# A change to a kernel

A Trainium2 kernel in raw Bass. Each change is traced through the code before it is run; then its result is given, and at the end why.

## The inputs

From the reference program:

~~~python
D_MODEL = 1024
BATCH = 1
SEQ = 512
DEPTH = 1
CHUNK = 64
Q_BLOCK = 128
ROPE_THETA = 10000.0
EPS = 1e-6
GN_EPS = 1e-5
NEG_BIG = -1e30
A_HEADS = 8
A_HEAD_DIM = 64
IDX_HEADS = 8
IDX_DIM = 64
TOPK_MAX = 256
A_WIDTH = A_HEADS * A_HEAD_DIM
R_HEADS = 4
R_QK_DIM = 128
R_V_DIM = 256
R_WIDTH = R_HEADS * R_V_DIM
D_FF = 2816
PLE_DIM = 256
IN_SPLITS = (
    A_HEADS * A_HEAD_DIM,
    A_HEAD_DIM,
    A_HEAD_DIM,
    IDX_HEADS * IDX_DIM,
    IDX_DIM,
    IDX_HEADS,
    R_HEADS * R_QK_DIM,
    R_HEADS * R_QK_DIM,
    R_HEADS * R_V_DIM,
    R_HEADS * R_V_DIM,
    D_MODEL,
    D_MODEL,
)
IN_WIDTH = sum(IN_SPLITS)
N_MIXERS = 4
NORM_EPS = 1e-6
GLA_HEADS = 4
GLA_DK = D_MODEL // 2
GLA_DV = D_MODEL
GLA_RANK = 16
GLA_TAU = 16.0
GLA_CHUNK = 64
GLA_IN = 2 * GLA_DK + 2 * GLA_DV + GLA_RANK
RWKV_HEAD = 64
RWKV_HEADS = D_MODEL // RWKV_HEAD
RWKV_DECAY_RANK = 64
RWKV_A_RANK = 64
RWKV_GATE_RANK = 128
RWKV_GN_EPS = 64e-5
RWKV_SHIFT_MIXES = 6
SB_HEADS = 16
def setup_inputs(seed=0):
    out = dict(first_inputs(seed))
    for name, value in second_inputs(seed + 1).items():
        if name != "x":
            out[name + "_2"] = value
    return out
def setup_inputs(seed=0):
    import zlib
    import numpy as np
    out = dict(_drawn_inputs(seed))
    spreads = {}
    factors = {'ffn1_norm': 3.48,
     'ret_gn': 4.979,
     'ffn2_norm': 3.613,
     'ple_norm': 31.231,
     'l0_gla_out_norm_2': 5.097,
     'l0_norm2_2': 4.155,
     'l0_ffn_conv_b_2': 4.284,
     'final_norm_2': 8.376}
    for name, (base, spread) in spreads.items():
        noise = np.random.default_rng([zlib.crc32(name.encode()), seed]).standard_normal(out[name].shape)
        drawn = base * np.exp(spread * noise) if base else spread * noise
        out[name] = jnp.asarray(drawn.astype(out[name].dtype))
    for name, factor in factors.items():
        out[name] = (out[name] * factor).astype(out[name].dtype)
    return out
~~~

## The kernel

This version passes the check below. Parts that the changes do not touch are left out, as marked.

~~~python
from contextlib import ExitStack
import numpy as np
import concourse.bass as bass
from concourse import mybir
F32 = mybir.dt.float32
F32R = mybir.dt.float32r
I32 = mybir.dt.int32
ALU = mybir.AluOpType
ACT = mybir.ActivationFunctionType
AX_X = mybir.AxisListType.X
P = 128
S = 512
# ... lines 13 to 20 left out
A_HEADS, A_DIM = 8, 64
# ... lines 22 to 24 left out
G_HEADS, G_DK, G_DV, G_RANK, G_TAU = 4, 128, 256, 16, 16.0
# ... lines 26 to 29 left out
TAKEN = -3.0e38
# ... lines 31 to 63 left out
       ("rv", 1),
       ("rq", 2), ("rscore", 1), ("topk", 3, 5),
       ("rk", 2), ("index", 2, 2), ("ry", 1), ("rsq", 1), ("topk", 3, 6),
       ("rg", 2, 0), ("rsum", 1), ("rot", "rq", 2), ("topk", 3, 7),
       ("rg", 2, 1), ("rfin", 1), ("rot", "rk", 2),
       ("rv", 2), ("index", 2, 3), ("topk", 2, 0), ("rlo", 1),
       ("rq", 3), ("rscore", 2), ("index", 1, 0), ("topk", 2, 1),
       ("rk", 3), ("ry", 2), ("rsq", 2), ("index", 1, 1), ("topk", 2, 2), ("topk", 2, 3),
       ("rg", 3, 0), ("index", 1, 2),
       ("rg", 3, 1), ("rsum", 2), ("rot", "rq", 3), ("topk", 2, 4), ("index", 1, 3), ("rfin", 2),
       ("rot", "rk", 3), ("topk", 2, 5),
       ("aq", 0),
       ("rv", 3), ("rot", "aq", 0), ("topk", 2, 6), ("rlo", 2),
       ("aq", 1), ("rscore", 3), ("topk", 2, 7),
       ("aq", 2), ("ry", 3), ("rsq", 3), ("rot", "aq", 1), ("topk", 1, 0),
       ("aq", 3), ("rsum", 3), ("rot", "aq", 2), ("rfin", 3),
       ("gb", 0), ("gate", "gb", 0), ("rot", "aq", 3), ("rlo", 3), ("gate", "ga", 0), ("topk", 1, 1),
       ("ga", 0), ("logits", 3), ("topk", 1, 2), ("topk", 1, 3), ("topk", 1, 4),
       ("wb", 0), ("logits", 0), ("topk", 1, 5), ("probs", 3),
       ("gb", 1), ("attend", 3), ("gate", "gb", 1),
       ("wb", 1), ("logits", 2), ("topk", 1, 6), ("topk", 1, 7), ("probs", 0),
       ("gb", 2), ("attend", 0), ("gate", "gb", 2), ("probs", 2),
       ("wb", 2), ("attend", 2), ("logits", 1), ("probs", 1),
       ("gb", 3), ("attend", 1), ("gate", "gb", 3),
       ("wb", 3),
       ("wa", 0), ("mg", 0), ("ga", 1), ("gate", "ga", 1), ("mg", 1), ("ga", 2), ("gate", "ga", 2), ("wa", 2), ("mg", 2),
       ("ga", 3), ("gate", "ga", 3), ("mg", 3)]
for _m in range(4, KD):
# ... lines 92 to 98 stand in the diff
       ("gsc", 3), ("gt", 1), ("gr", 2), ("gkv", 3), ("gr", 3), ("gout", 3), ("gn", 2), ("gt", 2), ("gt", 3),
       ("gr", 4), ("res", 3), ("gr", 5), ("gn", 3), ("gt", 4), ("gt", 5), ("gr", 6), ("gt", 6), ("gr", 7),
       ("gt", 7)]
GLA += [("gwout", m) for m in range(KD)]
PROJECTS = {"avw": (1, 1), "rv": (2, 2), "rg": (1, 1), "kk": (1, 1), "iq": (1, 1), "rq": (1, 1), "rk": (1, 1),
            "aq": (1, 1), "attend": (0, 1), "wa": (1, 2), "ga": (1, 1), "gb": (1, 1), "wb": (1, 1), "wout": (1, 1),
            "pgate": (1, 1), "pproj": (1, 4), "gva": (3, 4), "alpha": (0, 4), "gk": (1, 1), "gq": (1, 1),
            "gv": (2, 2), "gr": (1, 1), "gout": (0, 2), "gwout": (1, 1)}
GATES = ("rg", "ga", "gb", "pgate", "gr")
ROPE = ("kk", "iq", "aq", "rq", "rk")
class Plan:
    def __init__(self):
        self.slabs = self.tiles = self.mids = 0
        self.release = []
        self.width = []
        self.first = {}
    def up(self, name):
        self.first[name] = (self.slabs, self.tiles)
        for _ in range(2 * KF):
            self.tiles += 1
            self.release.append(("tile", self.tiles))
            self.width.append(SLAB)
        self.slabs += 2 * KF
    def down(self, name):
        self.first[name] = (self.slabs, self.tiles)
        for _ in range(KD):
            self.tiles += 1
            for s in range(DOWN_SLABS - 1):
# ... lines 127 to 132 left out
    def steps(self, name, steps):
        self.first[name] = (self.slabs, self.tiles)
        for step in steps:
# ... lines 136 to 138 left out
            for i in range(slabs):
                self.release.append(("tile", self.tiles))
                self.width.append({"avw": KD * AVW, "gva": min(3, KD - 3 * i) * GVA}.get(step[0], SLAB))
            self.slabs += slabs
def layer_program(nc, A, out):
# ... lines 144 to 150 left out
    plan.steps("gla", GLA)
# ... lines 152 to 154 left out
    with ExitStack() as ctx:
# ... lines 156 to 165 left out
        tmp = sb("tmp", [P, 6, S])
# ... lines 167 to 169 left out
        ones = sb("ones", [P, P])
        cols = sb("cols", [P, NCOLS])
        consts = sb("consts", [P, NCONST])
        eps = sb("eps", [P, 2])
        rstd_tok = sb("rstd_tok", [P, NT])
        small = sb("small", [P, 176])
        gate_t, up_t, sq = tmp[:, 0:2, :], tmp[:, 2:4, :], tmp[:, 4:6, :]
# ... lines 177 to 180 left out
        neg_max, row_sum, row_max, row_inv = (small[:, c:c + 16] for c in (16, 32, 64, 80))
        v_mean = small[:, 56:64]
        top8 = small[:, 168:176]
        head_sq, head_root, head_x, head_rstd = (small[:, c:c + 16] for c in (96, 112, 128, 144))
        ident = consts[:, C_ID:C_ID + P]
        gain_sq, tok_root = small[:, 40:48], small[:, 24:32]
# ... lines 187 to 189 left out
        with ExitStack() as region:
            yr_hi = sb("yr_hi", [P, KD, S], F32R, region)
            yr_lo = sb("yr_lo", [P, KD, S], F32R, region)
            with ExitStack() as inner:
# ... lines 194 to 196 left out
                bias = sb("bias", [P, NT * (NT + 1) // 2 * P], F32, inner)
# ... lines 198 to 215 left out
        with ExitStack() as region:
            gy_hi = sb("gy_hi", [P, KD, S], F32R, region)
            gy_lo = sb("gy_lo", [P, KD, S], F32R, region)
            gcum = sb("gcum", [P, G_HEADS, S], F32, region)
# ... lines 220 to 224 left out
            with ExitStack() as inner:
# ... lines 226 to 230 left out
                gsc = sb("gsc", [P, NT, P], F32, inner)
                gst = sb("gst", [P, 7, G_DV], F32, inner)
                go = sb("go", [P, G_HEADS, NT, G_DV], F32, inner)
# ... lines 234 to 314 left out
        al_ln = sem("al_ln")
        al_ready = sem("al_ready")
        gd_ready = sem("gd_ready")
# ... lines 318 to 332 left out
        gate_steps = [s[1:] if s[0] == "gate" else s for s in MIX + PLE_STEPS + GLA if s[0] in ("rg", "gate", "pgate", "gr")]
# ... lines 334 to 336 left out
                split_steps += [(s, 0), (s, 1)]
            elif s[0] in ("attend", "mg"):
                split_steps += [(s, 0)]
        split_steps += [(("gt", c), 0) for c in range(KD)]
        made_steps = [s for s in split_steps if s[0][0] != "attend"]
        lo_steps = [s for s in split_steps if s[0][0] != "rlo"]
        index_units = {b: A_HEADS * i for i, b in enumerate((3, 2, 1))}
        logit_steps = [s for s in MIX if s[0] == "logits"]
        attend_steps = [s for s in MIX if s[0] == "attend"]
        pt_base = {}
        for s in attend_steps:
            pt_base[s] = sum(2 * (t[1] + 1) for t in attend_steps[:attend_steps.index(s)])
        FFNS = 3
        def nth(steps, step):
            return steps.index(step)
        def gates_before(step):
            before = {"rg": 1, "ga": 1, "gb": 1, "pgate": 2, "gr": 2}[step[0]]
            return before * KF + nth(gate_steps, step)
        tmp_flat = tmp.rearrange("p a b -> p (a b)")
        z_gate, z_up = tmp_flat[:, 0:S + 2], tmp_flat[:, S + 2:2 * S + 4]
        y_gate = [tmp_flat[:, 2 * S + 4:3 * S + 4], tmp_flat[:, 3 * S + 4:4 * S + 4]]
        y_up, conv_v = tmp_flat[:, 4 * S + 4:5 * S + 4], side[:, 0, :]
        TABLES = [(C_INV_A, 0.25, cos_a, None), (C_INV_A, 0.0, sin_a, C_SGN_A),
                  (C_INV_R, 0.25, up_t[:, 0, :], None), (C_INV_R, 0.0, up_t[:, 1, :], C_SGN_R)]
        GATES_FFN = [0, KF + nth(gate_steps, ("pgate", 0)), 2 * KF + len(gate_steps)]
        bias_at = {0: 0, 1: P, 2: 3 * P, 3: 6 * P}
        wts_at = {0: 0, 1: 4 * P, 2: 7 * P, 3: 9 * P}
        probs_at = {3: 0, 0: 8 * S, 2: 0, 1: 6 * S}
# ... lines 365 to 370 stand in the diff
        def blk(b):
            return slice(b * P, (b + 1) * P)
        def load_count(n):
            return 16 * (n // RING + 1)
        block = ctx.enter_context(nc.Block())
        @block.sync
        def _(sp):
            def load(n, src):
                if n >= RING:
                    sp.wait_ge(lo_ready, n - RING + 1)
                sp.dma_start(w_raw[:, n % RING, 0:plan.width[n]], src).then_inc(raw_loaded[n % RING], 16)
            def load_up(name, w, first=0):
                n0 = plan.first[name][0]
                with sp.Fori(first // RING, 2 * KF // RING) as i:
                    for j in range(RING):
                        sp.wait_ge(lo_ready, i * RING + (n0 + j - RING + 1))
                        sp.dma_start(w_raw[:, (n0 + j) % RING, :], w[i * RING + j]).then_inc(raw_loaded[(n0 + j) % RING], 16)
            def load_down(name, w):
                n0 = plan.first[name][0]
                with sp.Fori(0, 2) as i:
                    for j in range(4 * DOWN_SLABS):
                        width, at = plan.width[n0 + j], (j % DOWN_SLABS) * SLAB
                        sp.wait_ge(lo_ready, i * (4 * DOWN_SLABS) + (n0 + j - RING + 1))
                        sp.dma_start(w_raw[:, (n0 + j) % RING, 0:width],
                                     w[i * 4 + j // DOWN_SLABS][:, at:at + width]).then_inc(raw_loaded[(n0 + j) % RING], 16)
            load(0, A["w_up1"][0])
            sp.dma_start(cols[:, :], A["vectors"]).then_inc(vec_loaded, 16)
            for c in range(KD):
# ... lines 399 to 459 left out
        def _(pool):
            pool.memset(ones[:, :], 1.0).then_inc(consts_set, 1)
            pool.memset(eps[:, 0:1], NORM_EPS).then_inc(consts_set, 1)
            pool.memset(eps[:, 1:2], GN_EPS).then_inc(consts_set, 1)
            def lo_part(slot, width, count):
                pool.wait_ge(hi_ready, count)
                for at in range(0, width, SLAB // 2):
                    part = slice(at, min(at + SLAB // 2, width))
                    ins = pool.tensor_tensor(w_lo[:, slot, part], w_raw[:, slot, part], w_hi[:, slot, part].bitcast(F32), ALU.subtract)
# ... lines 469 to 481 left out
            def rotate(of):
# ... lines 483 to 496 left out
                pool.tensor_tensor(dst, dst, y, ALU.add).then_inc(rope_ready, 1)
# ... lines 498 to 502 left out
            for step in MIX:
# ... lines 504 to 507 left out
                if step[0] == "rv":
                    for i in range(2):
                        pool.wait_ge(mean_ready, 2 * step[1] + i + 1)
                        part, mean = rv[:, step[1] % 2, 2 * i:2 * i + 2, :], v_mean[:, 4 * (step[1] % 2) + 2 * i:4 * (step[1] % 2) + 2 * i + 2]
                        pool.tensor_tensor(part, part, mean.unsqueeze(2).to_broadcast([P, 2, R_V]), ALU.add).then_inc(rv_ready, 1)
                if step[0] == "rlo":
                    for half in range(2):
                        pool.wait_ge(split_hi, nth(split_steps, (step, half)) + 1)
                        c = 2 * step[1] + half
                        pool.tensor_tensor(yr_lo[:, c, :], y_sq[:, half, :], yr_hi[:, c, :].bitcast(F32), ALU.subtract).then_inc(yr_ready, 1)
# ... lines 518 to 531 left out
        def _(act):
# ... lines 533 to 547 left out
            def norm_chunk(k, c, gain, tile=None):
                if tile is not None:
                    act.wait_ge(tile_freed, tile + 1)
                if gain is not None:
                    act.activation(u_hi[:, c, :], h[:, c, :], ACT.Copy, scale=gain).then_inc(u_hi_ready, 1)
# ... lines 553 to 556 left out
            def root_tok(stat):
                act.wait_ge(stat_done, stat)
                act.activation(tok_root[:, 0:NT], aux[:, 0, 0:NT], ACT.Sqrt, bias=eps[:, 0:1], scale=1.0 / D).then_inc(root_ready, 1)
            def root(k):
                act.wait_ge(stat_done, k + 1)
                act.activation(sq[:, 1, :], aux[:, 0, :], ACT.Sqrt, bias=eps[:, 0:1], scale=1.0 / D).then_inc(root_ready, 1)
# ... lines 563 to 582 left out
            def conv_up(f, name):
# ... lines 584 to 586 left out
                def last_tap(part, dst, i2, p):
                    act.wait_ge(tile_freed, i2 * 2 + (t0 + 2 * p + part + 1))
                    act.activation(dst, (z_gate, z_up)[part][:, 2:2 + S], ACT.Identity, scale=conv_col("conv_w2", i2, p, part),
                                   bias=conv_col("conv_b", i2, p, part)).then_inc(conv_tap, 1)
# ... lines 591 to 615 left out
            def ffn_down(name, k, gain):
                n0, t0 = plan.first[name]
                for m in range(KD):
                    if m < KD - 1:
                        split_slabs(n0 + DOWN_SLABS * (m + 1) + RING)
                    if name == "down3" and m == KD - 1:
                        act.wait_ge(sq_ready, SQ[6] + len(POOL_OUT))
                        for c in POOL_OUT:
                            act.activation(h[:, c, :], h[:, c, :], ACT.Copy, scale=col("final_norm_2", c)).then_inc(gained, 1)
                        act.activation(small[:, 4:5], eps[:, 0:1], ACT.Sqrt)
# ... lines 626 to 636 left out
            def table(i):
                dst, scale = TABLES[i][2:]
                act.wait_ge(angle_ready, i + 1)
                act.activation(dst, gate_t[:, 1, :], ACT.Sin, scale=1.0 if scale is None else consts[:, scale:scale + 1]).then_inc(table_ready, 1)
# ... lines 641 to 647 left out
            for c in range(KD):
                act.wait_ge(x_loaded[c], 16)
                act.activation(u_hi[:, c, :], h[:, c, :], ACT.Copy, scale=col("ffn1_norm", c)).then_inc(u_hi_ready, 1)
# ... lines 651 to 662 left out
            for step in MIX:
# ... lines 664 to 675 left out
                elif kind == "index":
                    nk = (step[1] + 1) * P
                    for hd in range(2 * step[2], 2 * step[2] + 2):
# ... lines 679 to 682 left out
                        act.activation(sq[:, j % 2, 0:nk], aux[:, 2 + j % 2, 0:nk], ACT.Relu, scale=A_DIM ** -0.5).then_inc(idx_relu, 1)
# ... lines 684 to 689 left out
                elif kind == "rsum":
                    act.wait_ge(var_ready, step[1] + 1)
                    act.activation(y_sq[:, 1, :], y_sq[:, 0, :], ACT.Sqrt).then_inc(root_ready, 1)
# ... lines 693 to 695 left out
                elif kind == "logits":
                    b, i = step[1], nth(logit_steps, step)
                    act.wait_ge(neg_ready, i + 1)
                    for hd in range(A_HEADS):
                        act.activation(probs_of(b, hd), probs_of(b, hd), ACT.Exp, bias=neg_max[:, 8 * (i % 2) + hd:8 * (i % 2) + hd + 1],
                                       accum_out=row_sum[:, 8 * (i % 2) + hd:8 * (i % 2) + hd + 1]).then_inc(exp_done, 1)
                elif kind == "attend":
# ... lines 703 to 708 left out
                    act.activation(ya_hi[:, :, blk(b)], tmp[:, 0, :].rearrange("p (c q) -> p c q", c=4), ACT.Copy).then_inc(split_hi, 1)
# ... lines 710 to 721 left out
                act.activation(sq[:, m % 2, :], h[:, m, :], ACT.Square).then_inc(sq_ready, 1)
            def gla_hi(c):
                if c < KD - 1:
                    act.wait_ge(u_used, c + 1)
                act.wait_ge(h_updated, c + 1)
                act.activation(u_hi[:, c, :], h[:, c, :], ACT.Copy, scale=small[:, 48 + c:49 + c]).then_inc(u_hi_ready, 1)
            for step in PLE_STEPS:
                n, t = plan.first[step]
                if step[0] == "pgate":
                    m = step[1]
                    if m == KD - 1:
                        for c in range(KD - 1):
                            gla_hi(c)
                    else:
                        split_slabs(n + PROJECTS["pgate"][0] + RING)
                    act.wait_ge(tile_freed, t + 1)
                    if m >= 2:
                        act.wait_ge(h_updated, m - 1)
                    act.activation(aux[:, 2 + m % 2, :], gate_t[:, m % 2, :], ACT.Sigmoid).then_inc(gate_act, 1)
                    if 2 <= m < KD - 1:
                        if m > 2:
                            gla_square(m - 1)
                    elif m == KD - 1:
                        gla_square(KD - 2)
                elif step[1] == 1:
                    gla_square(0)
                    gla_square(1)
                split_slabs(n + PROJECTS[step[0]][0] + RING)
# ... lines 750 to 755 stand in the diff
                kind = step[0]
                n, t = plan.first[step]
                if kind in GATES:
                    split_slabs(n + PROJECTS[kind][0] + RING)
# ... lines 760 to 775 stand in the diff
                    act.activation(gate_t[:, 1, :], gcum[:, r, :], ACT.Exp, scale=-1.0 / G_TAU).then_inc(ge_ready, 1)
                    act.wait_ge(gd_ready, r + 1)
                    act.activation(up_t[:, 0, :], up_t[:, 0, :], ACT.Exp, scale=1.0 / G_TAU).then_inc(ge_ready, 1)
                elif kind == "gsc":
                    r = step[1]
                    act.wait_ge(gke_done, r + 1)
                    if r:
                        act.wait_ge(gkv_done, 7 * r)
                    act.activation(gket[:, :, :], aux[:, 3, :].rearrange("p (a b) -> p a b", a=NT), ACT.Copy).then_inc(gke_ready, 1)
                elif kind == "gout":
                    r = step[1]
                    for tt in range(NT):
                        act.wait_ge(tile_freed, t + tt // 2 + 1)
                        if NT * r + tt >= 2:
                            act.wait_ge(go_sq, NT * r + tt - 1)
                        act.activation(sq[:, tt % 2, 0:G_DV], go[:, r, tt, :], ACT.Square,
                                       accum_out=head_sq[:, NT * r + tt:NT * r + tt + 1]).then_inc(go_sq, 1)
                    act.wait_ge(go_sq, NT * (r + 1))
                    act.activation(head_root[:, NT * r:NT * (r + 1)], head_sq[:, NT * r:NT * (r + 1)], ACT.Sqrt,
                                   bias=eps[:, 0:1], scale=1.0 / G_DV).then_inc(root_ready, 1)
                elif kind == "gr":
                    act.wait_ge(tile_freed, t + 1)
                    act.activation(gkq[:, step[1] % 2, :], gkq[:, step[1] % 2, :], ACT.Silu).then_inc(gate_act, 1)
                elif kind == "gt":
                    split_to_hi(step, 0, gy_hi[:, step[1], :], up_t[:, step[1] % 2, :])
                elif kind == "gwout":
                    norm_chunk(5, step[1], col("l0_norm2", step[1]), t)
                split_slabs(n + PROJECTS.get(kind, (0, 0))[0] + RING)
# ... lines 804 to 807 left out
            act.activation(small[:, 0:NT], aux[:, :, 0], ACT.Sqrt, bias=eps[:, 0:1], scale=1.0 / D).then_inc(root_ready, 1)
# ... lines 809 to 811 left out
        def _(dve):
            step_no = [0]
            def link(ins):
                step_no[0] += 1
                ins.then_inc(dve_step, 1)
                dve.wait_ge(dve_step, step_no[0])
# ... lines 818 to 825 left out
            def u_lo_chunk(k, c, gain):
                dve.wait_ge(u_hi_ready, KD * k + c + 1)
                dve.scalar_tensor_tensor(u_lo[:, c, :], h[:, c, :], gain, u_hi[:, c, :].bitcast(F32),
                                         ALU.mult, ALU.subtract).then_inc(u_ready, 1)
            def add_squares(total, e, first):
                if first:
                    dve.tensor_copy(total[:, :], sq[:, e % 2, :]).then_inc(sq_added, 1)
                else:
                    dve.wait_ge(sq_added, e)
                    dve.tensor_tensor(total[:, :], total[:, :], sq[:, e % 2, :], ALU.add).then_inc(sq_added, 1)
            def inverse_root(dst, ms, scale, epsilon, x, root):
                link(dve.tensor_scalar(x, ms, scale, epsilon, ALU.mult, ALU.add))
                return newton(dst, x, root)
            def newton(dst, x, root):
                link(dve.reciprocal(root, root))
                link(dve.tensor_tensor(x, x, root, ALU.mult))
                link(dve.tensor_tensor(x, x, root, ALU.mult))
                link(dve.tensor_scalar(x, x, -0.5, 1.5, ALU.mult, ALU.add))
# ... lines 844 to 851 left out
            def rstd_by_token(roots, count, k):
                dve.wait_ge(root_ready, roots)
                link(inverse_root(tok_out[:, 0:NT], aux[:, 0, 0:NT], 1.0 / D, NORM_EPS, tok_ms[:, 0:NT], tok_root[:, 0:NT]))
# ... lines 855 to 859 left out
            def ffn_up(f, name):
                t0 = plan.first[name][1]
                with dve.Fori(0, KF // 2) as i:
                    for b in range(2):
# ... lines 864 to 871 left out
                        dve.tensor_tensor(hid_lo[:, i * 2 + b, :], up_t[:, b, :], hid_hi[:, i * 2 + b, :].bitcast(F32),
                                          ALU.subtract).then_inc(hid_ready, 1)
            def conv_up(f, name):
# ... lines 875 to 885 left out
                def taps(part, y, i2, p):
                    z, c = (z_gate, z_up)[part], 2 * p + part
                    dve.wait_ge(conv_tap, i2 * 2 + (c + 1))
                    dve.scalar_tensor_tensor(y, z[:, 1:1 + S], conv_col("conv_w1", i2, p, part), y, ALU.mult, ALU.add).then_inc(conv_step, 1)
                    dve.wait_ge(conv_step, i2 * 2 + (c + 1))
                    dve.scalar_tensor_tensor(y, z[:, 0:S], conv_col("conv_w0", i2, p, part), y, ALU.mult, ALU.add).then_inc(conv_done, 1)
# ... lines 892 to 897 left out
                def hidden_lo(i2, p):
                    dve.wait_ge(prod_hi, i2 + (f * KF + p + 1))
                    dve.tensor_tensor(hid_lo[:, i2 + p, :], conv_v, hid_hi[:, i2 + p, :].bitcast(F32), ALU.subtract).then_inc(hid_ready, 1)
# ... lines 901 to 917 left out
            def table(i):
# ... lines 919 to 925 left out
                link(dve.tensor_scalar(angle, gate_t[:, 0, :].bitcast(I32), consts[:, inv:inv + 1], None, ALU.mult))
                link(dve.tensor_scalar(turns.bitcast(I32), angle, 1.0 / TWO_PI, quarter, ALU.mult, ALU.add))
                link(dve.tensor_copy(turns, turns.bitcast(I32)))
                for part in (PI_A, PI_B, PI_C):
                    link(dve.scalar_tensor_tensor(angle, turns, -part, angle, ALU.mult, ALU.add))
                link(dve.tensor_scalar(angle, angle, quarter * TWO_PI, PI_MAX, ALU.add, ALU.min))
                dve.tensor_scalar(angle, angle, -PI_MAX, None, ALU.max).then_inc(angle_ready, 1)
            def ffn_down(name, k, gain, half):
                t0 = plan.first[name][1]
                for m in range(KD):
                    dve.wait_ge(tile_done, t0 + m + 1)
                    dve.scalar_tensor_tensor(h[:, m, :], acc[:, (t0 + m) % BANKS, :], half, h[:, m, :],
                                             ALU.mult, ALU.add).then_inc(tile_freed, 1)
# ... lines 939 to 942 left out
            def lo_part(step, half, dst, src, hi):
                dve.wait_ge(split_hi, nth(split_steps, (step, half)) + 1)
                dve.tensor_tensor(dst, src, hi.bitcast(F32), ALU.subtract).then_inc(split_ready, 1)
# ... lines 946 to 956 left out
            link(dve.tensor_copy(sin_r[:, :], up_t[:, 1, :]))
            for step in MIX:
# ... lines 959 to 965 left out
                elif kind == "avt":
                    dve.wait_ge(avt_done, 1)
                    link(dve.tensor_copy(avt[:, :, :], aux[:, 3, 0:NT * AVW].rearrange("p (a b) -> p a b", a=NT)))
                    dve.tensor_scalar(avt[:, :, A_DIM:AVW], avt[:, :, A_DIM:AVW], A_HEADS ** -0.5, None, ALU.mult).then_inc(avt_ready, 1)
                    dve.wait_ge(avt_ready, 1)
                elif kind == "rv":
                    v = rv[:, step[1] % 2, :, :]
                    for i in range(2):
# ... lines 974 to 979 left out
                        link(dve.reduce_sum(mean, part, AX_X))
# ... lines 981 to 991 left out
                elif kind == "index":
                    b = step[1]
                    nk = (b + 1) * P
                    score = bias[:, bias_at[b]:bias_at[b] + nk]
                    for hd in range(2 * step[2], 2 * step[2] + 2):
# ... lines 997 to 1001 left out
                        else:
                            dve.wait_ge(idx_added, j)
                            dve.scalar_tensor_tensor(score, sq[:, j % 2, 0:nk], w, score, ALU.mult, ALU.add).then_inc(idx_added, 1)
                elif kind == "topk":
                    b = step[1]
                    nk = (b + 1) * P
                    score = bias[:, bias_at[b]:bias_at[b] + nk]
                    if step[2] == 0:
                        dve.wait_ge(idx_added, index_units[b] + A_HEADS)
                        link(dve.memset(score[0:CHUNK, nk - CHUNK:nk], NEG_BIG))
                    for _ in range(TOPK // 8 // TOPK_STEPS):
                        link(dve.max(top8, score))
                        link(dve.match_replace(score, top8, score, TAKEN))
                    if step[2] == TOPK_STEPS - 1:
                        link(dve.tensor_scalar(score, score, TAKEN, NEG_BIG, ALU.not_equal, ALU.mult))
# ... lines 1017 to 1023 left out
                elif kind == "rsq":
                    dve.wait_ge(ry_sq, 2 * step[1] + 2)
                    dve.tensor_tensor(ssum[:, :], y_sq[:, 0, :], y_sq[:, 1, :], ALU.add).then_inc(ry_sum, 1)
                elif kind == "rsum":
                    dve.wait_ge(stat_done, 3 + step[1])
                    dve.tensor_scalar(y_sq[:, 0, :], aux[:, 2, :], 1.0 / R_V, GN_EPS, ALU.mult, ALU.add).then_inc(var_ready, 1)
                elif kind == "rfin":
                    r = step[1]
                    dve.wait_ge(root_ready, 3 + r)
                    link(newton(ssum[:, :], y_sq[:, 0, :], y_sq[:, 1, :]))
# ... lines 1034 to 1040 left out
                elif kind == "logits":
                    b, i = step[1], nth(logit_steps, step)
                    nk = (b + 1) * P
                    if b == 0:
                        link(dve.memset(bias[:, 0:P], 0.0))
                        link(dve.memset(bias[0:CHUNK, CHUNK:P], NEG_BIG))
# ... lines 1047 to 1049 left out
                    for hd in range(A_HEADS):
                        j = A_HEADS * i + hd
                        dve.wait_ge(lg_done, j + 1)
                        dve.tensor_tensor_reduce(out=probs_of(b, hd), in0=aux[:, 2 + j % 2, 0:nk], in1=bias[:, bias_at[b]:bias_at[b] + nk],
                                                 scale=A_DIM ** -0.5, scalar=TAKEN, op0=ALU.add, op1=ALU.max,
# ... lines 1055 to 1057 left out
                elif kind == "probs":
# ... lines 1059 to 1062 left out
                    link(dve.reciprocal(row_inv[:, at:at + 8], row_sum[:, at:at + 8]))
                    for hd in range(A_HEADS):
                        dve.tensor_scalar(probs_of(b, hd), probs_of(b, hd), row_inv[:, at + hd:at + hd + 1], None, ALU.mult).then_inc(p_ready, 1)
                elif kind == "attend":
                    b = step[1]
                    dve.tensor_copy(tmp[:, 0, :], bank).then_inc(tile_freed, 1)
                    dve.wait_ge(tile_freed, t + 1)
                    lo_part(step, 0, ya_lo[:, :, blk(b)], tmp[:, 0, :].rearrange("p (c q) -> p c q", c=4), ya_hi[:, :, blk(b)])
# ... lines 1071 to 1079 left out
                elif kind == "mg":
# ... lines 1081 to 1084 left out
                    link(dve.tensor_tensor(x, x, up_t[:, 0, :], ALU.mult))
                    dve.tensor_tensor(x, x, branch_b[m % 4], ALU.add).then_inc(split_in, 1)
                    lo_part(step, 0, mg_lo[:, m, :], x, mg_hi[:, m, :])
                elif kind == "wout":
                    m = step[1]
                    dve.tensor_tensor(h[:, m, :], bank, h[:, m, :], ALU.add).then_inc(tile_freed, 1)
# ... lines 1091 to 1094 left out
            link(dve.tensor_tensor(small[:, 48:48 + KD], cols[:, COL["final_norm"]:COL["final_norm"] + KD],
                                   cols[:, COL["l0_norm1"]:COL["l0_norm1"] + KD], ALU.mult))
            link(dve.tensor_tensor(gain_sq, cols[:, COL["final_norm"]:COL["final_norm"] + KD],
                                   cols[:, COL["final_norm"]:COL["final_norm"] + KD], ALU.mult))
            for c in range(2):
                dve.wait_ge(p_split, c + 1)
                dve.wait_ge(plain_copied, c + 1)
                dve.tensor_tensor(p_lo[:, c, :], aux[:, 2 + c, :], p_hi[:, c, :].bitcast(F32), ALU.subtract).then_inc(hid_ready, 1)
            rstd_by_token(8, 4, 3)
            def ple_add(m):
                dve.wait_ge(gate_act, gates_before(("pgate", m)) + 1)
                gate = aux[:, 2 + m % 2, :]
                link(dve.tensor_tensor(gate, gate, proj[:, m, :], ALU.mult))
                dve.tensor_tensor(h[:, m, :], h[:, m, :], gate, ALU.add).then_inc(h_updated, 1)
            def gla_lo(c):
                dve.wait_ge(u_hi_ready, KD * 4 + c + 1)
                dve.scalar_tensor_tensor(u_lo[:, c, :], h[:, c, :], small[:, 48 + c:49 + c], u_hi[:, c, :].bitcast(F32),
                                         ALU.mult, ALU.subtract).then_inc(u_ready, 1)
            def ple_squares(m):
# ... lines 1114 to 1117 left out
                else:
                    dve.wait_ge(sq_added, SQ[4] + m)
                    total, total2 = (ssum[:, :], ssum2) if m == KD - 1 else (aux[:, 0, :], aux[:, 1, :])
                    dve.tensor_tensor(total, aux[:, 0, :], sq[:, m % 2, :], ALU.add)
                    dve.scalar_tensor_tensor(total2, sq[:, m % 2, :], gain_sq[:, m:m + 1], aux[:, 1, :], ALU.mult, ALU.add).then_inc(sq_added, 1)
# ... lines 1123 to 1153 left out
            link(dve.tensor_scalar(a_tok, aux[:, 0, 0:NT], 1.0 / D, NORM_EPS, ALU.mult, ALU.add))
            link(dve.tensor_scalar(small[:, 12:12 + NT], a_tok, NORM_EPS, None, ALU.mult))
            dve.scalar_tensor_tensor(x_tok, aux[:, 0, NT:2 * NT], 1.0 / D, small[:, 12:12 + NT], ALU.mult, ALU.add).then_inc(ms2_ready, 1)
            dve.wait_ge(root_ready, 10)
            link(newton(tok_out, tok_ms, tok_root))
            link(dve.tensor_copy(rstd_tok[:, :], tok_out[:, 0:NT]))
            keep = ssum
            for step in GLA:
                kind = step[0]
                n, t = plan.first[step]
                bank = acc[:, t % BANKS, :]
                if kind in PROJECTS:
                    dve.wait_ge(tile_done, t + 1)
                if kind == "gva":
                    for tt in range(NT):
                        bank = acc[:, (t + tt) % BANKS, :]
                        if tt == 2:
                            spread_diag(0, tok_out[:, 0:NT])
                            spread_diag(1, tok_out[:, NT:2 * NT]).then_inc(diag_ready, 1)
                        dve.wait_ge(tile_done, t + tt + 1)
                        dve.tensor_scalar(alow_k[:, tt, :], bank[:, G_DV:GVA], rstd_tok[:, tt:tt + 1], None, ALU.mult)
                        dve.tensor_scalar(gvt[:, 0, tt, :], bank[:, 0:G_DV], rstd_tok[:, tt:tt + 1], None, ALU.mult).then_inc(tile_freed, 1)
                    dve.wait_ge(alow_turned, 1)
                    dve.tensor_copy(alow_t[0:G_RANK, :], aux[0:G_RANK, 3, :]).then_inc(alow_ready, 1)
                    dve.wait_ge(rstd_spread, 3)
                    link(dve.tensor_copy(rstd[:, :], aux[:, 1, :]))
                    dve.tensor_copy(gres, aux[:, 2, :]).then_inc(rstd_ready, 1)
                    dve.wait_ge(rstd_ready, 5)
                    link(dve.memset(keep[:, :], 1.0))
                    link(dve.memset(keep[:, 0:S:CHUNK], 0.0))
                elif kind == "alpha":
                    for c in range(G_HEADS):
                        dve.wait_ge(tile_done, t + c + 1)
# ... lines 1187 to 1196 stand in the diff
                elif kind in ("gk", "gq"):
                    dve.tensor_tensor(gkq[:, 1 if kind == "gq" else 0, :], bank, rstd[:, :], ALU.mult).then_inc(tile_freed, 1)
                elif kind == "gv":
                    for i in range(2):
                        dve.wait_ge(tile_done, t + i + 1)
                        dve.tensor_tensor(gvt[:, step[1] % 2, 2 * i:2 * i + 2, :], acc[:, (t + i) % BANKS, :].rearrange("p (a b) -> p a b", a=2),
                                          rstd_tok[:, 2 * i:2 * i + 2].unsqueeze(2).to_broadcast([P, 2, G_DV]), ALU.mult).then_inc(tile_freed, 1)
# ... lines 1204 to 1210 stand in the diff
                    dve.wait_ge(ge_ready, 3 * r + 2)
                    dve.scalar_tensor_tensor(gqd[:, :], gkq[:, 1, :], G_DK ** -0.5, gate_t[:, 0, :], ALU.mult, ALU.mult)
                    dve.tensor_tensor(gki[:, :], gkq[:, 0, :], gate_t[:, 1, :], ALU.mult)
                    dve.wait_ge(ge_ready, 3 * r + 3)
                    dve.tensor_tensor(up_t[:, 1, :], gkq[:, 0, :], up_t[:, 0, :], ALU.mult).then_inc(gqk_ready, 1)
                elif kind == "gsc":
                    r = step[1]
                    dve.wait_ge(gs_done, r + 1)
                    for e in range(2):
                        rows = slice(e * CHUNK, (e + 1) * CHUNK)
                        link(dve.tensor_scalar(gsc[rows, :, rows], aux[rows, 2, 0:NT * CHUNK].rearrange("p (a b) -> p a b", a=NT),
                                               -SCORE_MAX, SCORE_MAX, ALU.max, ALU.min))
                        ins = dve.tensor_tensor(gsc[rows, :, rows], gsc[rows, :, rows], consts[rows, C_MASK:C_MASK + CHUNK].unsqueeze(1).to_broadcast([CHUNK, NT, CHUNK]), ALU.mult)
                    ins.then_inc(gsc_ready, 1)
                elif kind == "gkv":
                    r = step[1]
                    for n in range(7):
                        kv = state_bank(n)
                        dve.wait_ge(gkv_done, 7 * r + (4 if n < 4 else 7))
                        if n == 0:
                            dve.tensor_copy(gst[:, 0, :], kv).then_inc(gst_ready, 1)
                        else:
                            end = n * CHUNK + CHUNK - 1
                            dve.wait_ge(gst_ready, 7 * r + n)
                            dve.scalar_tensor_tensor(gst[:, n, :], gst[:, n - 1, :], gate_t[:, 0, end:end + 1], kv, ALU.mult, ALU.add).then_inc(gst_ready, 1)
                elif kind == "gout":
                    r = step[1]
                    for i in range(2):
                        dve.wait_ge(tile_done, t + i + 1)
                        dve.tensor_copy(go[:, r, 2 * i:2 * i + 2, :], acc[:, (t + i) % BANKS, :].rearrange("p (a b) -> p a b", a=2)).then_inc(tile_freed, 1)
                elif kind == "gn":
# ... lines 1242 to 1244 left out
                    link(inverse_root(head_rstd[:, four], head_sq[:, four], 1.0 / G_DV, NORM_EPS, head_x[:, four], head_root[:, four]))
                    for tt in range(NT):
                        ins = dve.tensor_scalar(go[:, r, tt, :], go[:, r, tt, :], head_rstd[:, NT * r + tt:NT * r + tt + 1], None, ALU.mult)
                    ins.then_inc(gon_ready, 1)
                elif kind == "gr":
                    if step[1] == 0:
                        dve.wait_ge(gqk_ready, G_HEADS)
# ... lines 1252 to 1259 left out
                elif kind == "gwout":
                    m = step[1]
                    dve.tensor_tensor(h[:, m, :], bank, h[:, m, :], ALU.add).then_inc(tile_freed, 1)
# ... lines 1263 to 1267 left out
            link(dve.tensor_scalar(small[:, 8:8 + NT], aux[:, :, 0], 1.0 / D, NORM_EPS, ALU.mult, ALU.add))
            link(newton(rstd_tok[:, :], small[:, 8:8 + NT], small[:, 0:NT]))
# ... lines 1270 to 1276 left out
        def _(pe):
# ... lines 1278 to 1292 left out
            def sums(k):
                pe.wait_ge(sq_added, SQ[k + 1])
                claim(0)
                if k in SPREAD:
                    for i, total in enumerate((ssum, ssum2) if k == 4 else (ssum,)):
                        for tt in range(NT):
                            last = pe.matmul(aux[:, 0, i * NT + tt:i * NT + tt + 1], total[:, blk(tt)], ones[:, 0:1], start=True, stop=True)
                else:
                    last = pe.matmul(aux[:, 0, :], ones[:, :], ssum[:, :], start=True, stop=True)
# ... lines 1302 to 1304 left out
            def spread(k):
                pe.wait_ge(diag_ready, SPREAD.index(k) + 1)
                for i in range(2 if k == 4 else 1):
                    last = pe.matmul(aux[:, 1 + i, :], ones[:, :], sq[:, i, :], start=True, stop=True)
# ... lines 1309 to 1324 left out
            def final_sums():
                pe.wait_ge(sq_added, SQ[7] - 1)
                for tt in range(NT):
                    pe.matmul(aux[:, tt, 0:1], ssum[:, blk(tt)], ones[:, 0:1], start=True, stop=False)
                pe.wait_ge(sq_ready, SQ[7])
                for tt in range(NT):
                    last = pe.matmul(aux[:, tt, 0:1], sq[:, (SQ[7] - 1) % 2, blk(tt)], ones[:, 0:1], start=False, stop=True)
# ... lines 1332 to 1334 left out
                for i in range(2):
                    pe.matmul(acc[:, i, :], ones[:, :], diag, start=True, stop=True).then_inc(out_spread, 1)
# ... lines 1337 to 1384 left out
            for step in MIX:
# ... lines 1386 to 1443 left out
                elif kind == "rsum":
# ... lines 1445 to 1447 left out
                    pe.matmul(aux[:, 2, :], ones[:, :], ssum[:, :], start=True, stop=True).then_inc(stat_done, 1)
# ... lines 1449 to 1487 left out
                    fm_tile(t, [(n, b) for b in range(KD)], yr_hi, yr_lo)
                elif kind == "wout":
                    fm_tile(t, [(n, b) for b in range(KD)], mg_hi, mg_lo,
                            (lambda c: (split_ready, nth(lo_steps, (("mg", c), 0)) + 1)) if step[1] == 0 else None)
            ffn_up(2, "up2")
            ffn_down(1, "down2")
            for step in PLE_STEPS:
                n, t = plan.first[step]
                if step[0] == "pgate":
                    fm_tile(t, [(n, b) for b in range(KD)], u_hi, u_lo, (lambda c: (u_ready, KD * 3 + c + 1)) if step[1] == 0 else None,
                            (lambda: spread(3)) if step[1] == 1 else None, u_used if step[1] == KD - 1 else None)
                    if step[1] == 0:
                        sums(3)
                else:
                    pe.wait_ge(hid_ready, 2 * KF + 2)
                    for i in range(4):
                        fm_tile(t + i, [(n, 2 * i), (n, 2 * i + 1)], p_hi, p_lo)
            def turn_alow():
                pe.wait_ge(tile_freed, plan.first[("gva", 0)][1] + NT)
                for tt in range(NT):
                    last = pe.transpose(aux[0:G_RANK, 3, blk(tt)], alow_k[:, tt, :], ident)
                last.then_inc(alow_turned, 1)
                free_when[3] = (alow_ready, 1)
                spread(4)
            for step in GLA:
                kind = step[0]
                n, t = plan.first[step]
                if kind == "gva":
# ... lines 1516 to 1522 stand in the diff
                                free_bank(t + tt)
                            o = acc[:, (t + tt) % BANKS, 0:GVA]
                            if tt == 0:
                                pe.wait_ge(u_ready, KD * 4 + k + 1)
                            pe.matmul(o, u_lo[:, k, blk(tt)], w_hi[:, slot, columns], start=k == 0, stop=False)
                            pe.matmul(o, u_hi[:, k, blk(tt)], w_lo[:, slot, columns], start=False, stop=False)
                            last = pe.matmul(o, u_hi[:, k, blk(tt)], w_hi[:, slot, columns], start=False, stop=k == KD - 1)
                            if k == KD - 1:
                                last.then_inc(tile_done, 1)
                elif kind == "alpha":
                    pe.wait_ge(alow_ready, 1)
                    pe.wait_ge(ple_loaded, 32)
                    for c in range(G_HEADS):
                        free_bank(t + c)
                        pe.matmul(acc[:, (t + c) % BANKS, :], walpha[0:G_RANK, blk(c)], alow_t[0:G_RANK, :], start=True, stop=True).then_inc(tile_done, 1)
                elif kind == "gv":
                    token_tiles(t, n, G_DV, 2, 4)
                elif kind in ("gk", "gq", "gr"):
                    fm_tile(t, [(n, b) for b in range(KD)], u_hi, u_lo, None, turn_alow if step == ("gk", 0) else None)
                elif kind == "gsc":
                    r = step[1]
                    pe.wait_ge(gqk_ready, r + 1)
                    claim(3)
                    for tt in range(NT):
                        last = pe.transpose(aux[:, 3, blk(tt)], up_t[:, 1, blk(tt)], ident)
                    last.then_inc(gke_done, 1)
                    free_when[3] = (gke_ready, r + 1)
                    claim(2)
# ... lines 1551 to 1556 left out
                elif kind == "gkv":
                    r = step[1]
                    pe.wait_ge(gke_ready, r + 1)
                    pe.wait_ge(tile_freed, plan.first[("gv", r)][1] + 2 if r else plan.first[("gva", 0)][1] + NT)
# ... lines 1561 to 1567 left out
                elif kind == "gout":
                    r = step[1]
                    pe.wait_ge(gsc_ready, r + 1)
                    for tt in range(NT):
# ... lines 1572 to 1574 left out
                        last = pe.matmul(o, gsc[:, tt, :], gvt[:, r % 2, tt, :], start=True, stop=True)
# ... lines 1576 to 1583 left out
                elif kind == "gt":
# ... lines 1585 to 1587 left out
                    for tt in range(NT):
                        last = pe.transpose(aux[:, 2 + c % 2, blk(tt)], go[:, c // 2, tt, blk(c % 2)], ident)
# ... lines 1590 to 1622 left out
def kernel(**inputs):
# ... lines 1624 to 1639 left out
    for step in MIX:
# ... lines 1641 to 1650 left out
    gq, gk, gv, gr, glow = (g_in[:, i:j] for i, j in ((0, 512), (512, 1024), (1024, 2048), (2048, 3072), (3072, 3088)))
    gt = {"gq": _blocks(gq), "gk": _blocks(gk), "gr": _blocks(gr), "gwout": _blocks(a["l0_gla_w_out_2"])}
    gla = []
    for step in GLA:
        if step[0] == "gv":
            gla += list(_halves(gv[:, step[1] * G_DV:(step[1] + 1) * G_DV]))
        elif step[0] in gt:
# ... lines 1658 to 1670 left out
    arrays = {
# ... lines 1672 to 1684 left out
        "w_gva": _moving(np.concatenate([gv[:, 0:G_DV], glow], 1)),
# ... lines 1686 to 1700 left out
~~~

## The check

Each version is built for the chip and then run in the instruction-level simulator with its race detector on. The run must end, and the outputs must be finite and agree with the reference within bounds. A version can fail by a data race, a semaphore race, a deadlock, NaN or inf, wrong values, a read of memory that it has not written, or a refusal by the build. The simulator fills memory that was never written with NaN and refuses most reads of bytes that still belong to an earlier tile. The race detector takes semaphore waits and drains, with what follows from them, as order. Queue order serves between TensorE's matmuls and transposes, except in the row-tile case below; on another engine it does not order a compute instruction's write after an earlier compute instruction's read, whatever the distance. It also counts as data races, when nothing orders them, two engines on one PSUM bank and 32-partition quadrant, reads included; two matmuls from different row tiles of one tiling mode into one bank and quadrant; and two Pool instructions in which different Q7 cores both read or both write the same 16 partitions, the cores being counted from each operand's start partition. A wait on an engine's compute instruction covers its earlier compute instructions. Most reads of SBUF or PSUM bytes last written under another tensor's name are refused, padding included.

## Change 1, to the kernel above

~~~diff
--- before.py
+++ after.py
@@ -92,7 +92,7 @@
     MIX += [("gb", _m), ("gate", "gb", _m), ("wb", _m), ("ga", _m), ("gate", "ga", _m)] + ([("wa", _m)] if _m % 2 == 0 else []) + [("mg", _m)]
 MIX += [("wout", m) for m in range(KD)]
 PLE_STEPS = [("pgate", 0), ("pgate", 1), ("pproj", 0), ("pproj", 1)] + [("pgate", m) for m in range(2, KD)]
-GLA = [("gva", 0), ("gk", 0), ("alpha",), ("gq", 0), ("cum",), ("gpre", 0), ("gv", 1), ("gsc", 0),
+GLA = [("gva", 0), ("gk", 0), ("alpha",), ("gq", 0), ("cum", 0), ("gpre", 0), ("cum", 1), ("cum", 2), ("gv", 1), ("cum", 3), ("gsc", 0),
        ("res", 0), ("gk", 1), ("gkv", 0), ("gq", 1), ("gout", 0), ("gpre", 1), ("gv", 2), ("gsc", 1), ("res", 1),
        ("gk", 2), ("gkv", 1), ("gq", 2), ("gout", 1), ("gn", 0), ("gpre", 2), ("gv", 3), ("gsc", 2), ("res", 2),
        ("gk", 3), ("gkv", 2), ("gq", 3), ("gout", 2), ("gn", 1), ("gpre", 3), ("gr", 0), ("gr", 1), ("gt", 0),
@@ -365,6 +365,7 @@
         def probs_of(b, hd):
             n = (b + 1) * P
             return probs[:, probs_at[b] + hd * n:probs_at[b] + (hd + 1) * n]
+        al_tmp = [go[:, 2 + c // 2, 2 * (c % 2):2 * (c % 2) + 2, :].rearrange("p a b -> p (a b)") for c in range(G_HEADS)]
         def state_bank(c):
             at = (c // 2) % 2 * G_DV
             return aux[:, c // 4 * 2 + c % 2, at:at + G_DV]
@@ -750,6 +751,7 @@
             gla_hi(KD - 1)
             act.dma_start(walpha[0:G_RANK, :], A["w_alpha"]).then_inc(ple_loaded, 16)
             gla_square(KD - 1)
+            act.activation(small[:, 4:5], eps[:, 0:1], ACT.Sqrt)
             act.wait_ge(ms2_ready, 1)
             act.activation(tok_root, tok_ms, ACT.Sqrt).then_inc(root_ready, 2)
             for step in GLA:
@@ -760,16 +762,16 @@
                 if kind == "alpha":
                     for c in range(G_HEADS):
                         act.wait_ge(tile_freed, t + c + 1)
-                        act.activation(tmp[:, c, :], gcum[:, c, :], ACT.Abs).then_inc(al_ln, 1)
+                        act.activation(al_tmp[c], gcum[:, c, :], ACT.Abs).then_inc(al_ln, 1)
                     for c in range(G_HEADS):
                         act.wait_ge(al_ln, c + 1)
-                        act.activation(tmp[:, c, :], tmp[:, c, :], ACT.Exp, scale=-1.0).then_inc(al_ln, 1)
+                        act.activation(al_tmp[c], al_tmp[c], ACT.Exp, scale=-1.0).then_inc(al_ln, 1)
                     for c in range(G_HEADS):
                         act.wait_ge(al_ln, G_HEADS + c + 1)
-                        act.activation(tmp[:, c, :], tmp[:, c, :], ACT.Ln, bias=ones[:, 0:1]).then_inc(al_ln, 1)
+                        act.activation(al_tmp[c], al_tmp[c], ACT.Ln, bias=ones[:, 0:1]).then_inc(al_ln, 1)
                 elif kind == "gpre":
                     r = step[1]
-                    act.wait_ge(al_ready, G_HEADS)
+                    act.wait_ge(al_ready, r + 1)
                     if r:
                         act.wait_ge(gst_ready, 7 * r)
                     act.activation(gate_t[:, 0, :], gcum[:, r, :], ACT.Exp, scale=1.0 / G_TAU).then_inc(ge_ready, 1)
@@ -1187,10 +1189,10 @@
                         dve.tensor_scalar(gcum[:, c, :], acc[:, (t + c) % BANKS, :], col("b_alpha", c), None, ALU.add).then_inc(tile_freed, 1)
                     dve.memset(gsc[:, :, :], 0.0)
                 elif kind == "cum":
-                    for c in range(G_HEADS):
-                        dve.wait_ge(al_ln, 2 * G_HEADS + c + 1)
-                        link(dve.scalar_tensor_tensor(tmp[:, c, :], gcum[:, c, :], 0.0, tmp[:, c, :], ALU.min, ALU.subtract))
-                        dve.tensor_tensor_scan(gcum[:, c, :], keep[:, :], tmp[:, c, :], 0.0, ALU.mult, ALU.add).then_inc(al_ready, 1)
+                    c = step[1]
+                    dve.wait_ge(al_ln, 2 * G_HEADS + c + 1)
+                    link(dve.scalar_tensor_tensor(al_tmp[c], gcum[:, c, :], 0.0, al_tmp[c], ALU.min, ALU.subtract))
+                    dve.tensor_tensor_scan(gcum[:, c, :], keep[:, :], al_tmp[c], 0.0, ALU.mult, ALU.add).then_inc(al_ready, 1)
                 elif kind == "res":
                     for c in (2 * step[1], 2 * step[1] + 1):
                         dve.scalar_tensor_tensor(h[:, c, :], h[:, c, :], col("final_norm", c), gres, ALU.mult, ALU.mult)
@@ -1204,7 +1206,7 @@
                 elif kind == "gpre":
                     r = step[1]
                     cum = gcum[:, r, :].rearrange("p (n c) -> p n c", c=CHUNK)
-                    dve.wait_ge(al_ready, G_HEADS)
+                    dve.wait_ge(al_ready, r + 1)
                     dve.tensor_tensor(up_t[:, 0, :].rearrange("p (n c) -> p n c", c=CHUNK), cum[:, :, CHUNK - 1:CHUNK].to_broadcast([P, S // CHUNK, CHUNK]),
                                       cum, ALU.subtract).then_inc(gd_ready, 1)
                     dve.wait_ge(tile_freed, plan.first[("gq", r)][1] + 1)
@@ -1516,7 +1518,7 @@
                     for k in range(KD):
                         slot, columns = (n + k // 3) % RING, slice(k % 3 * GVA, (k % 3 + 1) * GVA)
                         slabs_ready(n + k // 3)
-                        if k == 6:
+                        if k == 5:
                             sums(4)
                         for tt in range(NT):
                             if k == 0:
~~~

### Trace

1. The diff, hunk by hunk.
 - `GLA`: `("cum",)` becomes `("cum", 0..3)`. Order is now cum 0, gpre 0, cum 1, cum 2, gv 1, cum 3, gsc 0.
 - `al_tmp[c]`: four [P, 512] views of `go[:, 2:4]`.
 - ACT: a new Sqrt of `eps[:, 0:1]` into `small[:, 4:5]` before the `ms2_ready` wait.
 - ACT alpha: scratch moves from `tmp[:, c]` to `al_tmp[c]`; ACT gpre waits `al_ready` r+1 instead of 4.
 - DVE cum: one head per step, on `al_tmp`.
 - DVE gpre: waits `al_ready` r+1.
 - PE gva: `sums(4)` is issued at k = 5, not 6.

2. Step keys. `plan.first[step]` serves every engine's loop. The four `("cum", c)` tuples are distinct. "cum" is not in `PROJECTS`, so ACT's tail call is `split_slabs(n + 0 + RING)`. In `kernel`, the printed branches test only "gv" and the names in `gt`. The bodies of `Plan.steps` (136 to 138) are left out; single-element `("alpha",)` and two-element steps already coexist there.

3. Shape of `al_tmp`. `go` is [P, 4, 4, 256]. c = 0 gives `go[:, 2, 0:2, :]`, c = 1 `go[:, 2, 2:4, :]`, c = 2 `go[:, 3, 0:2, :]`, c = 3 `go[:, 3, 2:4, :]`. Each is 2 x 256 = 512 contiguous fp32, equal to `gcum[:, c, :]`. The four are disjoint. `go` is bound before the list is built. All operands are SBUF fp32 on 128 partitions, which ACT and DVE may use.

4. Could ACT's early write into `go` hit bytes an older tensor still needs? `go` was first written at gout 0; now it is written in alpha. The write follows `act.wait_ge(tile_freed, t + c + 1)`. That increment comes from the DVE add of `b_alpha`, which itself waits `tile_done` of the alpha matmul. A wait on a compute instruction covers its engine's earlier compute instructions, so PE work up to alpha and DVE work through PLE and gva are behind it. ACT's own older reads return through `gate_act`, waited by `ple_add`. Tensors of the same nesting do not share its bytes. The layout before line 231 is not fully printed, but earlier-region users lie behind these waits.

5. Values and order in `al_tmp`. Abs writes with `al_ln` 1 to 4. Exp waits c+1, giving 5 to 8. Ln waits 4+c+1, giving 9 to 12. Cum 0 waits 9, cum 1 waits 10, cum 2 waits 11, cum 3 waits 12. Only ACT increments `al_ln`, in queue order. The STT is linked before the scan reads it. First read of `go` bytes follows a write under the same name.

6. Does gout overwrite scratch still being read? gout 2 on DVE writes `go[:, 2]`, the bytes of c = 0 and 1. Queue order would not order this write after the scans' reads. DVE has, however, executed `dve.wait_ge(al_ready, r + 1)` in gpre 2, value 3, and scans 0 and 1 are increments 1 and 2. gout 3 writes `go[:, 3]`, bytes of c = 2 and 3; gpre 3 comes first with value 4. gout 0 and 1 write `go[:, 0:2]`, which is disjoint.

7. `gcum`. The Abs read of `gcum[:, c]` precedes `al_ln`, so the scan's overwrite is ordered. The STT read is closed by `link`. ACT gpre r reads `gcum[:, r]` after r+1 scans, and scans run in head order. For r = 0 ACT reads head 0 while DVE may scan head 1: different bytes. For r = 3 the value is 4, as needed.

8. `gate_t` and `up_t` lose their alpha use. Is anything ordered only by that? ACT's first new write is `gate_t[:, 0, :]` in gpre 0 after `al_ready` 1, a DVE scan behind all DVE work on PLE. The Sigmoid reads of `gate_t` are covered through `gate_act`, then DVE, then `al_ready`. DVE's first write of `up_t[:, 0, :]` in gpre 0 follows FFN use of `up_t`. Those reads signalled `hid_ready` to PE, and PE's later `tile_done` was waited by DVE. `gate_t[:, 1, :]` follows the same `al_ready` wait.

9. Deadlock by the new order? ACT finishes alpha with no need of cum. DVE does cum 0 (`al_ready` 1), gives `gd_ready` 1, and waits `ge_ready` 2 then 3. ACT gpre 0 needs `al_ready` 1 and `gd_ready` 1 only. DVE then does cum 1 and 2 (`al_ln` 10, 11, already produced), gv 1, cum 3. PE's gv 1 does not wait on `al_ready` in the printed lines; gsc 0 waits `gqk_ready` 1 from gpre 0. No cycle. `al_ready` has one incrementing engine.

10. `keep = ssum`. It is set in gva with `link` after `rstd_ready`. The printed gpre and gv 1 code between scans writes `up_t`, `gqd`, `gki`, `gvt`, not `ssum`. Scan 3 therefore still sees the mask.

11. `sums(4)` at k = 5. It waits `sq_added`, from DVE `ple_squares(7)`, fed by `gla_square(KD - 1)`. That ACT step follows `gla_hi(KD - 1)`, needing `h_updated` 8, and the `u_used` waits are met by pgate 7. None of these printed waits need gva chunk 5 or 6. Both k = 5 and k = 6 need only work already ahead of `sums`. Bank `aux` 0 was last read by the DVE adds before the `sq_added` increment, and the output uses different banks from `acc`, so open accumulations keep their bits. The Trainium skill's PSUM page says `first_mm` clears only its own bank and quadrants. DVE lines 1123 to 1153 are left out.

12. The dummy Sqrt. `eps` was set at the start. Its output column 4 has no printed reader. Known `small` uses nearby are 12:16, 24:32, 40:56, and at the end 0:4 and 8:12. Could `tok_ms` cover column 4? Its definition is left out; if it did, the dummy would race with the DVE write of `x_tok`. If only `tok_out` covered it, the DVE write comes after `root_ready` 10, behind the dummy. The same column serves the same purpose in `ffn_down("down3")`. It cannot be settled from the printed lines. The Trainium skill's ScalarE page explains the motive: switching table sets costs about 2.7 µs, here paid before the wait.

13. Weighing. No printed line gives a fault. The riskiest new access is the reuse of `go[:, 2:4]`; its reuse by gout is closed by `dve.wait_ge(al_ready, r + 1)` in gpre 2 and 3, and its first write by the alpha `tile_freed` wait. The remaining doubt is column 4 of `small`, which would show as a data race. The forecast is a pass.

Verdict before the run: it passes the check (chance of passing: 80 in 100).

### Result

The version passed the check.

## Why change 1 passed

A near version failed with a data race:

~~~text
RaceCondition: Single-core race (core 0)
WRITE(tmp) without proper synchronization with prior op WRITE(tmp) which is Activation instruction #558, but this WRITE is only synchronized with Activation instructions through #556.
Prior Instruction I-2649 : ACT Activation wait:S[al_ln]>=7 out=[dt.float32@tmp_set+1024:[[3072, 128], [1, 512]]] in=[dt.float32@tmp_set+1024:[[3072, 128], [1, 512]], dt.float32@ones_set:[[128, 128], [1, 1]], 1, 0] func=ActivationFunctionType.Ln  update:S[al_ln]++1
[cut]
~~~

From that version to this one (the hunks that bear on the fault; one other is left out):

~~~diff
--- before.py
+++ after.py
@@ -366,4 +366,5 @@
             n = (b + 1) * P
             return probs[:, probs_at[b] + hd * n:probs_at[b] + (hd + 1) * n]
+        al_tmp = [go[:, 2 + c // 2, 2 * (c % 2):2 * (c % 2) + 2, :].rearrange("p a b -> p (a b)") for c in range(G_HEADS)]
         def state_bank(c):
             at = (c // 2) % 2 * G_DV
@@ -761,11 +763,11 @@
                     for c in range(G_HEADS):
                         act.wait_ge(tile_freed, t + c + 1)
-                        act.activation(tmp[:, c, :], gcum[:, c, :], ACT.Abs).then_inc(al_ln, 1)
+                        act.activation(al_tmp[c], gcum[:, c, :], ACT.Abs).then_inc(al_ln, 1)
                     for c in range(G_HEADS):
                         act.wait_ge(al_ln, c + 1)
-                        act.activation(tmp[:, c, :], tmp[:, c, :], ACT.Exp, scale=-1.0).then_inc(al_ln, 1)
+                        act.activation(al_tmp[c], al_tmp[c], ACT.Exp, scale=-1.0).then_inc(al_ln, 1)
                     for c in range(G_HEADS):
                         act.wait_ge(al_ln, G_HEADS + c + 1)
-                        act.activation(tmp[:, c, :], tmp[:, c, :], ACT.Ln, bias=ones[:, 0:1]).then_inc(al_ln, 1)
+                        act.activation(al_tmp[c], al_tmp[c], ACT.Ln, bias=ones[:, 0:1]).then_inc(al_ln, 1)
                 elif kind == "gpre":
                     r = step[1]
@@ -1190,6 +1192,6 @@
                     c = step[1]
                     dve.wait_ge(al_ln, 2 * G_HEADS + c + 1)
-                    link(dve.scalar_tensor_tensor(tmp[:, c, :], gcum[:, c, :], 0.0, tmp[:, c, :], ALU.min, ALU.subtract))
-                    dve.tensor_tensor_scan(gcum[:, c, :], keep[:, :], tmp[:, c, :], 0.0, ALU.mult, ALU.add).then_inc(al_ready, 1)
+                    link(dve.scalar_tensor_tensor(al_tmp[c], gcum[:, c, :], 0.0, al_tmp[c], ALU.min, ALU.subtract))
+                    dve.tensor_tensor_scan(gcum[:, c, :], keep[:, :], al_tmp[c], 0.0, ALU.mult, ALU.add).then_inc(al_ready, 1)
                 elif kind == "res":
                     for c in (2 * step[1], 2 * step[1] + 1):
~~~

The place most likely to break is the scratch of heads not yet scanned. `gate_t` is `tmp[:, 0:2, :]` and `up_t` is `tmp[:, 2:4, :]`, while `("gpre", 0)` now precedes `("cum", 1)` and `("cum", 2)`. In `gpre` 0 DVE writes `up_t[:, 0, :]`, which is `tmp[:, 2, :]`, and ACT writes both rows of `gate_t`. `al_tmp` lies in `go[:, 2:4]`, so none of these writes reaches it.

The near version kept the scratch in `tmp`. Its message names the Ln with `S[al_ln]>=7`; `G_HEADS + c + 1` is 7 for c = 2, and `tmp_set+1024` is row 2. The later write is ordered only through #556, two before #558: likely the Ln of head 0, which `cum` 0 awaits with `al_ln` 9, whereas head 2's Ln raises it to 11. The writer is unnamed; it is likely DVE's `ALU.subtract` into `up_t[:, 0, :]`. The same overlap would also let `gpre` 0 destroy scratch before `cum` 1 and `cum` 2 read it (not run).

The kernel before the change was protected by `al_ready` at `G_HEADS`: all four scans preceded `gpre`. The deciding rule, from the check's terms and the message, is that a wait covers an engine only through the awaited instruction; the aliasing is in the code.

On a chip. No chip run of this version is shown, and a pass in the simulator leaves that open.

The trace in hindsight. Step 7 has one false detail, harmless to the verdict: DVE cannot scan head 1 while ACT reads head 0 of `gcum`, because DVE waits for `ge_ready` 2 and 3 inside `gpre` 0 before it reaches `cum` 1, as step 9 itself says. Steps 3 to 6 decided it: four disjoint views of `go`, first written behind `tile_freed` and overwritten only after `al_ready` 3 and 4. Step 8 looked at earlier users of `gate_t` and `up_t`, but did not say that `gpre` 0 would hit pending scratch had it stayed in `tmp`; step 10 lists the writes between the scans without drawing that conclusion. The pass settles, for the simulator, the doubts over column 4 of `small` in step 12 and over `kernel` and `Plan.steps` in step 2. Steps 2, 4, 11 and 12 rested partly on left-out lines; step 4's claim on tensors sharing bytes rested on a layout not fully printed.

To carry over. When a whole-batch wait is weakened to one item so that a later stage starts early, list that stage's writes through every alias and compare them with the scratch of the items still pending.
